# A change to a kernel

A Trainium2 kernel in Tile. Each change is traced through the code before it is run; then its result is given, and at the end why.

## The inputs

From the reference program:

~~~python
D_MODEL = 1024
BATCH = 1
SEQ = 2048
DEPTH = 2
N_MEM = 256
N_MIXERS = 2
N_A = (DEPTH + 1) // 2
N_B = DEPTH // 2
MIX_WIDTH = D_MODEL
MEM_HEADS = 4
MEM_HEAD_DIM = MIX_WIDTH // 4 // MEM_HEADS
MEM_WIDTH = MEM_HEADS * MEM_HEAD_DIM
MIXER_WIDTH = MIX_WIDTH - MEM_WIDTH
GLA_HEADS = 4
GLA_DV = MIXER_WIDTH // GLA_HEADS
GLA_DK = GLA_DV // 2
GLA_HK = GLA_HEADS * GLA_DK
GLA_GATE_RANK = 16
GLA_GATE_TAU = 16.0
GLA_CHUNK = 64
GLA_IN = 2 * GLA_HK + MIXER_WIDTH + GLA_GATE_RANK + MEM_WIDTH + MIX_WIDTH
DIL_GROUPS = ((128, 1), (512, 4), (2048, 16))
DIL_HEADS = 6
DIL_HEAD_DIM = MIXER_WIDTH // DIL_HEADS
DIL_IN = len(DIL_GROUPS) * 3 * MIXER_WIDTH + MEM_WIDTH + MIX_WIDTH
ROPE_THETA = 500000.0
ROPE_DIM = DIL_HEAD_DIM // 4
NORM_EPS = 1e-6
kernel_name = "hybrid_gla_dilated_memxattn"
_drawn_inputs = setup_inputs
def setup_inputs(seed: int = 0) -> dict:
    key = jax.random.key(seed)
    ks = jax.random.split(key, 16)
    f32 = jnp.float32
    nrm = lambda k, shape, scale: jax.random.normal(k, shape, f32) * scale
    return {
        "x": nrm(ks[0], (BATCH, SEQ, D_MODEL), 1.0),
        "mem": nrm(ks[1], (BATCH, N_MEM, D_MODEL), 1.0),
        "mem_norm_w": 1.0 + nrm(ks[2], (D_MODEL,), 0.02),
        "norm_w": 1.0 + nrm(ks[3], (DEPTH, D_MODEL), 0.02),
        "w_memkv": nrm(ks[4], (DEPTH, D_MODEL, 2 * MEM_WIDTH), D_MODEL ** -0.5),
        "w_out": nrm(ks[5], (DEPTH, MIX_WIDTH, D_MODEL), MIX_WIDTH ** -0.5),
        "w_in_a": nrm(ks[6], (N_A, D_MODEL, GLA_IN), D_MODEL ** -0.5),
        "w_gate_up": nrm(ks[7], (N_A, GLA_GATE_RANK, GLA_HK), GLA_GATE_RANK ** -0.5),
        "b_gate": nrm(ks[8], (N_A, GLA_HK), 0.1),
        "gla_norm_w": 1.0 + nrm(ks[9], (N_A, GLA_DV), 0.02),
        "w_in_b": nrm(ks[10], (N_B, D_MODEL, DIL_IN), D_MODEL ** -0.5),
        "final_norm_w": 1.0 + nrm(ks[11], (D_MODEL,), 0.02),
    }
def setup_inputs(seed=0):
    import zlib
    import numpy as np
    out = dict(_drawn_inputs(seed))
    spreads = {}
    factors = {'mem_norm_w': 8.0,
     'norm_w': 3.057,
     'b_gate': 2.872,
     'gla_norm_w': 5.984,
     'final_norm_w': 2.829}
    for name, (base, spread) in spreads.items():
        noise = np.random.default_rng([zlib.crc32(name.encode()), seed]).standard_normal(out[name].shape)
        drawn = base * np.exp(spread * noise) if base else spread * noise
        out[name] = __import__('jax').numpy.asarray(drawn.astype(out[name].dtype))
    for name, factor in factors.items():
        out[name] = (out[name] * factor).astype(out[name].dtype)
    return out
~~~

## The kernel

This version passes the check below. Parts that the changes do not touch are left out, as marked.

~~~python
import math
from contextlib import ExitStack
import concourse.bass as bass
import concourse.tile as tile
from concourse import mybir
F32 = mybir.dt.float32
F32R = mybir.dt.float32r
F16 = mybir.dt.float16
BF16 = mybir.dt.bfloat16
I32 = mybir.dt.int32
AF = mybir.ActivationFunctionType
ALU = mybir.AluOpType
AX = mybir.AxisListType
P = 128
T = 2048
D = 1024
KT = 8
NB = 16
EPS = 1e-6
HA = 4
DK = 96
DV = 192
NMEM = 256
SQ = 2.0 ** -16
SP = 2.0 ** 14
NEG = -3.0e38
GROUPS = ((1, 16), (4, 4), (16, 1))
SWAP = [(i + 16) % 32 for i in range(32)]
def trunk(ctx, tc, a, out):
    nc = tc.nc
    PE, V, A, G, SY = nc.tensor, nc.vector, nc.scalar, nc.gpsimd, nc.sync
    uid = [0]
    def tl(pool, shape, dt, tag):
        uid[0] += 1
        return pool.tile(shape, dt, name=f"{tag}_{uid[0]}", tag=tag)
    def pool(name, bufs=1, side="left", space=None):
        kw = {"space": space} if space is not None else {"side": side}
        return tc.tile_pool(name=name, bufs=bufs, **kw)
    PS = bass.MemoryType.PSUM
# ... lines 40 to 43 left out
    dram = ctx.enter_context(pool("dram", 1, space=bass.MemoryType.DRAM))
    cp = ctx.enter_context(pool("const", 1))
    sp = ctx.enter_context(pool("small", 4))
    stg = ctx.enter_context(pool("stg", 1))
    def bank(p_):
        return tl(p_, [P, 512], F32, p_.name)
    def cload(name, shape, dt=F32, src=None):
        t = tl(cp, shape, dt, name)
        SY.dma_start(t, a[name] if src is None else src)
        return t
# ... lines 54 to 60 left out
    G.memset(one1, 1.0)
    def bcast_row(ap, n):
        return bass.AP(tensor=ap.tensor, offset=ap.offset, ap=[[0, P], [1, n]])
    def pow2(dst_s, dst_inv, src, lo, target):
        e = tl(sp, [P, 1], F32, "p2e")
        V.tensor_scalar(out=e, in0=src, scalar1=lo, scalar2=None, op0=ALU.max)
        V.tensor_scalar(out=e.bitcast(I32), in0=e.bitcast(I32), scalar1=0x7F800000,
                        scalar2=None, op0=ALU.bitwise_and)
        V.tensor_scalar(out=dst_inv, in0=e, scalar1=1.0 / target, scalar2=None, op0=ALU.mult)
        V.reciprocal(dst_s, dst_inv)
    def colsum(src):
        t = bank(ps_tr)
        PE.matmul(t[:, 0:1], ones, src, start=True, stop=True)
        return t[:, 0:1]
    def load_w(wt, srcs, n, invh, staging, tag):
        raw = tl(staging, [P, KT, n], F32, tag) if n <= 256 else tl(staging, [P, KT * 400], F32, tag)[:, :KT * n].rearrange("p (k n) -> p k n", k=KT)
        for c0, ap in srcs:
            m = ap.shape[1]
            v = ap.rearrange("(k p) n -> p k n", p=P)
            for k0 in (0, 4):
                SY.dma_start(raw[:, k0:k0 + 4, c0:c0 + m], v[:, k0:k0 + 4, :])
        rm = tl(sp, [P, 1], F32, "rm")
        V.tensor_reduce(out=rm, in_=raw.rearrange("p k n -> p (k n)"), axis=AX.X,
                        op=ALU.max, apply_absolute_value=True)
        tot = colsum(rm)
        s = tl(sp, [P, 1], F32, "ws")
        inv = tl(cp, [P, 1], F32, f"winv{uid[0]}")
        pow2(s, inv, tot, 2.0 ** -20, 2.0 ** 13)
        A.activation(out=wt[:, 0], in_=raw, func=AF.Copy, scale=s)
        V.scalar_tensor_tensor(out=wt[:, 1], in0=raw, scalar=s, in1=wt[:, 0],
                               op0=ALU.mult, op1=ALU.subtract)
        if invh is not None:
            V.tensor_tensor(out=inv, in0=inv, in1=invh, op=ALU.mult)
        return inv
    def load_w256(ap, invh, wpool, spool=None):
        wt = tl(wpool, [P, 2, KT, 256], F16, "w")
        return wt, load_w(wt, [(0, ap)], 256, invh, spool or stg, "stg")
    def rstd_of(ss, n, dim):
        t = tl(sp, [P, n], F32, f"rs{n}")
        A.activation(out=t, in_=ss, func=AF.Ln, scale=1.0 / dim, bias=eps)
        A.activation(out=t, in_=t, func=AF.Exp, scale=-0.5)
        return t
    def rowss(x, junkp):
        j = tl(junkp, [P, D], BF16, "e")
        ss = tl(sp, [P, 1], F32, "ss")
        A.activation(out=j, in_=x, func=AF.Square, accum_out=ss)
        return ss
    def split_T(src, n, emit):
        for k0 in range(0, n, 4):
            k1 = min(k0 + 4, n)
            t = bank(ps_tr)
            for k in range(k0, k1):
                PE.transpose(t[:, (k - k0) * P:(k - k0 + 1) * P], src[:, k * P:(k + 1) * P], ident)
            emit(k0, k1, t[:, :(k1 - k0) * P])
    def mm3(o, sh, sl, mh, ml, first, last):
        PE.matmul(o, sh, mh, start=first, stop=False)
        PE.matmul(o, sh, ml, start=False, stop=False)
        PE.matmul(o, sl, mh, start=False, stop=last)
    def proj(o, hT, wt, c0, n):
        for k in range(KT):
            mm3(o, hT[:, 0, k, :], hT[:, 1, k, :], wt[:, 0, k, c0:c0 + n], wt[:, 1, k, c0:c0 + n],
                k == 0, k == KT - 1)
    def mem_kv(i, memT, kt_, vm, spools):
        wk = tl(spools[0], [P, KT, 256], F32, "stg")
        SY.dma_start(wk, a["w_memkv"][i, :, 0:256].rearrange("(k p) n -> p k n", p=P))
# ... lines 126 to 138 left out
        V.tensor_copy(vm.rearrange("p a b -> p (a b)"), t)
    def mem_attn(kt_, vm, qm, om, wk, tg):
        qmT = tl(wk, [P, 256], F32, tg[0])
        def emit(k0, k1, t):
            V.tensor_copy(qmT, t)
        split_T(qm, 2, emit)
        den = tl(sp, [P, 4], F32, "mden")
        mx = tl(sp, [P, 4], F32, "mmx")
        ps = []
        for hh in range(2):
            s = bank(ps_g)
            for pr in range(2):
                PE.matmul(s[:, pr * 256:(pr + 1) * 256], qmT[hh * 64:(hh + 1) * 64, pr * P:(pr + 1) * P],
                          kt_[hh * 64:(hh + 1) * 64, pr, :], start=True, stop=True)
            m2 = mx[:, hh * 2:hh * 2 + 2]
            V.tensor_reduce(out=m2, in_=s.rearrange("p (a b) -> p a b", a=2), axis=AX.X, op=ALU.max)
            V.tensor_scalar(out=m2, in0=m2, scalar1=-0.125, scalar2=None, op0=ALU.mult)
            p_ = tl(wk, [P, 512], F32, tg[1 + hh])
            ps.append(p_)
            for pr in range(2):
                j = pr * 2 + hh
                A.activation(out=p_[:, pr * 256:(pr + 1) * 256], in_=s[:, pr * 256:(pr + 1) * 256],
                             func=AF.Exp, scale=0.125, bias=m2[:, pr:pr + 1], accum_out=den[:, j:j + 1])
        o = bank(ps_g)
        for hh in range(2):
            def emit2(k0, k1, t, hh=hh):
                A.activation(out=ps[hh], in_=t, func=AF.Copy)
            split_T(ps[hh], 4, emit2)
            pt = ps[hh]
            for pr in range(2):
                j = pr * 2 + hh
                for m in range(2):
                    PE.matmul(o[:, j * 64:(j + 1) * 64], pt[:, (pr * 2 + m) * P:(pr * 2 + m + 1) * P],
                              vm[:, m, j * 64:(j + 1) * 64], start=m == 0, stop=m == 1)
        V.reciprocal(den, den)
        for j in range(4):
            V.tensor_scalar(out=om[:, j * 64:(j + 1) * 64], in0=o[:, j * 64:(j + 1) * 64],
                            scalar1=den[:, j:j + 1], scalar2=None, op0=ALU.mult)
    def silu(ps, n, inv, neg, dst, wk):
        e = tl(wk, [P, 512], F32, "e")
        for c0 in range(0, n, 512 if len(inv) == 1 else 256):
            j = c0 // 256
            w = min(n, 512) if len(inv) == 1 else 256
            V.tensor_scalar(out=e[:, c0:c0 + w], in0=ps[:, c0:c0 + w], scalar1=neg[j], scalar2=87.0,
                            op0=ALU.mult, op1=ALU.min)
        A.activation(out=e[:, :n], in_=e[:, :n], func=AF.Exp)
        A.activation(out=e[:, :n], in_=e[:, :n], func=AF.Ln, bias=one1)
        A.activation(out=e[:, :n], in_=e[:, :n], func=AF.Exp, scale=-1.0)
        for c0 in range(0, n, 512 if len(inv) == 1 else 256):
            j = c0 // 256
            w = min(n, 512) if len(inv) == 1 else 256
            V.scalar_tensor_tensor(out=dst[:, c0:c0 + w], in0=ps[:, c0:c0 + w], scalar=inv[j],
                                   in1=e[:, c0:c0 + w], op0=ALU.mult, op1=ALU.mult)
    def neg_of(inv):
        t = tl(cp, [P, 1], F32, f"neg{uid[0]}")
        V.tensor_scalar(out=t, in0=inv, scalar1=-1.0, scalar2=None, op0=ALU.mult)
        return t
    x, w_in_a, w_in_b = a["x"], a["w_in_a"], a["w_in_b"]
    hT_d = [tl(dram, [P, 2, KT, P], F16, f"hTd{b}") for b in range(NB)]
    og_d = [tl(dram, [P, 768], F32, f"ogd{b}") for b in range(NB)]
    x1_d = tl(dram, [T, D], F32, "x1d")
    o_d = [[tl(dram, [P, T], F32, f"od{h}_{g}") for g in range(3)] for h in range(6)]
    st_d = [tl(dram, [2, 3, T], F32, f"std{h}") for h in range(6)]
    f_d = [tl(dram, [3, T], F32, f"fd{h}") for h in range(6)]
    kv_d = tl(dram, [2, P, 512], F32, "kvd")
    br_d = [tl(dram, [P, T], F32, f"brd{k}") for k in range(KT)]
    pa_ctx = ctx.enter_context(ExitStack())
    ca = pa_ctx.enter_context(pool("ca", 1))
    wp = pa_ctx.enter_context(pool("wpa", 5))
    sga = pa_ctx.enter_context(pool("sga", 1))
    KT0 = tl(ca, [P, 2, NMEM], F32, "KT0")
    V0 = tl(ca, [P, 2, 256], F32, "V0")
    def norm_w_scaled(i, p_):
        nwb = tl(p_, [P, D], F32, f"nwb{i}")
        SY.dma_start(nwb, bcast_row(a["norm_w"][i], D))
        m = tl(sp, [P, 1], F32, "rm")
        V.tensor_reduce(out=m, in_=nwb, axis=AX.X, op=ALU.max, apply_absolute_value=True)
        s = tl(sp, [P, 1], F32, "ws")
        inv = tl(cp, [P, 1], F32, f"invh{i}")
        pow2(s, inv, m, 2.0 ** -20, 2.0 ** 9)
        V.tensor_scalar(out=nwb, in0=nwb, scalar1=s, scalar2=None, op0=ALU.mult)
        return nwb, inv
    with ExitStack() as c1:
        k0 = c1.enter_context(pool("k0", 1, "right"))
        w1 = c1.enter_context(pool("w1", 1, "right"))
        s1 = c1.enter_context(pool("s1", 1, "right"))
        k1 = c1.enter_context(pool("k1", 2, "right"))
        k2 = c1.enter_context(pool("k2", 1, "right"))
        def load_x(b):
            xt = tl(k1, [P, D], F32, "x")
            SY.dma_start(xt, x[b * P:(b + 1) * P, :])
            return xt
        xts = {0: load_x(0)}
        nw0, invh0 = norm_w_scaled(0, k0)
        def lw1(cols):
            n = sum(c[1] for c in cols)
            wt = tl(w1, [P, 2, KT, n], F16, f"w1_{cols[0][0]}")
            srcs, o = [], 0
            for c0, m in cols:
                srcs.append((o, w_in_a[:, c0:c0 + m]))
                o += m
            return wt, load_w(wt, srcs, n, invh0, s1, "s1")
        wv0, iv0 = lw1([(768, 384), (1536, 16)])
        wv1, iv1 = lw1([(1152, 384)])
        wk_, ik = lw1([(384, 384)])
        wq_, iq = lw1([(0, 384)])
        iqs = tl(cp, [P, 1], F32, "iqs")
        V.tensor_scalar(out=iqs, in0=iq, scalar1=DK ** -0.5, scalar2=None, op0=ALU.mult)
        wgu = tl(k0, [17, 384], F32, "wgu")
        SY.dma_start(wgu[0:16, :], a["w_gate_up"])
        SY.dma_start(wgu[16:17, :], a["b_gate"])
        gnw = tl(ca, [P, DV], F32, "gnw")
        SY.dma_start(gnw, bcast_row(a["gla_norm_w"][0], DV))
        tri = tl(k0, [P, P], F32, "tri")
# ... lines 253 to 260 left out
        for i in range(2):
            t = tl(k0, [P, 512], F32, f"AT{i}")
            G.memset(t, 0.0)
            ATs.append(t)
        S = tl(k1, [DK, HA, DV], F32, "S")
        G.memset(S, 0.0)
        def ga(b):
            xt = xts.pop(b)
            if b + 1 < NB:
                xts[b + 1] = load_x(b + 1)
            r = rstd_of(rowss(xt, k2), 1, D)
            V.scalar_tensor_tensor(out=xt, in0=xt, scalar=r, in1=nw0, op0=ALU.mult, op1=ALU.mult)
            hT = tl(k1, [P, 2, KT, P], F16, "hT")
            def emit(k0, k1_, t):
                hi = hT[:, 0, k0:k1_, :].rearrange("p k n -> p (k n)")
                A.activation(out=hi, in_=t, func=AF.Copy)
                V.tensor_tensor(out=hT[:, 1, k0:k1_, :].rearrange("p k n -> p (k n)"), in0=t, in1=hi,
                                op=ALU.subtract)
            split_T(xt, KT, emit)
            SY.dma_start(hT_d[b], hT)
            return hT
        def pre(b, hT):
            v = tl(k1, [P, 768], F32, "v")
            p0 = bank(ps_mm)
            proj(p0[:, :400], hT, wv0, 0, 400)
            gl = tl(k2, [P, 16], F32, "gl")
            V.tensor_scalar(out=gl, in0=p0[:, 384:400], scalar1=iv0, scalar2=None, op0=ALU.mult)
            A.activation(out=v[:, 0:384], in_=p0[:, :384], func=AF.Copy, scale=iv0)
            t = bank(ps_tr)
            PE.transpose(t[:16, :P], gl, ident)
            glT = tl(k2, [32, P], F32, "glT")
            G.memset(glT, 1.0)
            V.tensor_copy(glT[0:16, :], t[:16, :P])
            z = bank(ps_g)
            PE.matmul(z[:, :384], glT[0:17, :], wgu, start=True, stop=True)
            la = tl(k2, [P, 384], F32, "la")
            A.activation(out=la, in_=z[:, :384], func=AF.Abs)
            A.activation(out=la, in_=la, func=AF.Exp, scale=-1.0)
            A.activation(out=la, in_=la, func=AF.Ln, bias=one1)
            V.scalar_tensor_tensor(out=la, in0=z[:, :384], scalar=0.0, in1=la, op0=ALU.min,
                                   op1=ALU.subtract)
            bb = bank(ps_g)
            PE.matmul(bb[:, :384], tri, la, start=True, stop=True)
            eb = tl(k1, [P, 384], F32, "eb")
            enb = tl(k1, [P, 384], F32, "enb")
            elb = tl(k1, [P, 384], F32, "elb")
            A.activation(out=enb, in_=bb[:, :384], func=AF.Exp, scale=-1.0)
            A.activation(out=eb, in_=bb[:, :384], func=AF.Exp)
            br = bank(ps_g)
            PE.matmul(br[:, :384], rev, la, start=True, stop=True)
            A.activation(out=elb, in_=br[:, :384], func=AF.Exp)
            dc = bank(ps_g)
            for h in range(HA):
                PE.matmul(dc[:DK, 2 * h:2 * h + 2], la[:, h * DK:(h + 1) * DK], ind, start=True, stop=True)
            dec = tl(k1, [DK, 8], F32, "dec")
            A.activation(out=dec, in_=dc[:DK, 0:8], func=AF.Exp)
            p1 = bank(ps_mm)
            proj(p1[:, :384], hT, wv1, 0, 384)
            A.activation(out=v[:, 384:768], in_=p1[:, :384], func=AF.Copy, scale=iv1)
            p2 = bank(ps_mm)
            proj(p2[:, :384], hT, wk_, 0, 384)
            V.scalar_tensor_tensor(out=enb, in0=p2[:, :384], scalar=ik, in1=enb, op0=ALU.mult, op1=ALU.mult)
            V.scalar_tensor_tensor(out=elb, in0=p2[:, :384], scalar=ik, in1=elb, op0=ALU.mult, op1=ALU.mult)
            p3 = bank(ps_mm)
            proj(p3[:, :384], hT, wq_, 0, 384)
            V.scalar_tensor_tensor(out=eb, in0=p3[:, :384], scalar=iqs, in1=eb, op0=ALU.mult, op1=ALU.mult)
            return v, eb, enb, elb, dec
        def gla(b, r, S):
            v, eb, enb, elb, dec = r
            qT = tl(k1, [DK, 512], F32, "qT")
            kT = tl(k1, [DK, 512], F32, "kT")
            for src, dst, on_act in ((enb, kT, True), (eb, qT, False)):
                t = bank(ps_tr)
                for h in range(HA):
                    PE.transpose(t[:DK, h * P:(h + 1) * P], src[:, h * DK:(h + 1) * DK], ident)
                if on_act:
                    A.activation(out=dst, in_=t[:DK, :], func=AF.Copy)
                else:
                    V.tensor_copy(dst, t[:DK, :])
            am = bank(ps_g)
            for h in range(HA):
                PE.matmul(am[:, h * P:(h + 1) * P], kT[:, h * P:(h + 1) * P], qT[:, h * P:(h + 1) * P],
                          start=True, stop=True)
            AT = ATs[b % 2]
            V.copy_predicated(AT.rearrange("p (h i) -> p h i", h=HA),
                              cmask.unsqueeze(1).to_broadcast([P, HA, P]),
                              am.rearrange("p (h i) -> p h i", h=HA))
            Ss = [S]
            for c in range(2):
                Sn = tl(k1, [DK, HA, DV], F32, "S")
                for hp in range(2):
                    t = bank(ps_g)
                    for hh in range(2):
                        h = hp * 2 + hh
                        PE.matmul(t[:DK, hh * DV:(hh + 1) * DV], elb[c * 64:(c + 1) * 64, h * DK:(h + 1) * DK],
                                  v[c * 64:(c + 1) * 64, h * DV:(h + 1) * DV], start=True, stop=True)
                    for hh in range(2):
                        h = hp * 2 + hh
                        V.scalar_tensor_tensor(out=Sn[:, h, :], in0=Ss[-1][:, h, :],
                                               scalar=dec[:, 2 * h + c:2 * h + c + 1],
                                               in1=t[:DK, hh * DV:(hh + 1) * DV], op0=ALU.mult, op1=ALU.add)
                Ss.append(Sn)
                if c == 0:
                    ob = [bank(ps_o), bank(ps_o)]
                    for h in range(HA):
                        o = ob[h // 2][:, (h % 2) * DV:(h % 2 + 1) * DV]
                        PE.matmul(o, AT[:, h * P:(h + 1) * P], v[:, h * DV:(h + 1) * DV], start=True, stop=False)
                        for cc in range(2):
                            PE.matmul(o[cc * 64:(cc + 1) * 64, :],
                                      qT[:, h * P + cc * 64:h * P + (cc + 1) * 64], Ss[cc][:, h, :],
                                      start=False, stop=True)
            ss = tl(sp, [P, 4], F32, "ss4")
            oj = tl(k2, [P, DV], BF16, "oj")
            for h in range(HA):
                A.activation(out=oj, in_=ob[h // 2][:, (h % 2) * DV:(h % 2 + 1) * DV], func=AF.Square,
                             accum_out=ss[:, h:h + 1])
            r4 = rstd_of(ss, 4, DV)
            og = tl(k1, [P, 768], F32, "og")
            for h in range(HA):
                V.scalar_tensor_tensor(out=og[:, h * DV:(h + 1) * DV],
                                       in0=ob[h // 2][:, (h % 2) * DV:(h % 2 + 1) * DV],
                                       scalar=r4[:, h:h + 1], in1=gnw, op0=ALU.mult, op1=ALU.mult)
            SY.dma_start(og_d[b], og)
            return Ss[-1]
        pres = {0: pre(0, ga(0))}
        hT1 = ga(1)
        w2 = []
        wo = []
        for b in range(NB):
            S = gla(b, pres.pop(b), S)
            if b + 1 < NB:
                hTn = ga(b + 2) if b + 2 < NB else None
                pres[b + 1] = pre(b + 1, hT1)
                hT1 = hTn
            if b == 1:
                big = tl(s1, [P, KT * 400], F32, "s1")
                memT = big[:, 0:2048].rearrange("p (k n) -> p k n", k=KT)
                mnw = big[:, 2048:3072]
                SY.dma_start(mnw, bcast_row(a["mem_norm_w"], D))
                for m in range(2):
                    mt = tl(k1, [P, D], F32, "x")
                    SY.dma_start(mt, a["mem"][m * P:(m + 1) * P, :])
                    r = rstd_of(rowss(mt, k2), 1, D)
                    V.scalar_tensor_tensor(out=mt, in0=mt, scalar=r, in1=mnw, op0=ALU.mult, op1=ALU.mult)
                    def emit(k0_, k1_, t, m=m):
                        V.tensor_copy(memT[:, k0_:k1_, m * P:(m + 1) * P], t.rearrange("p (k n) -> p k n", n=P))
                    split_T(mt, KT, emit)
                mem_kv(0, memT, KT0, V0, (stg, sga))
                tk = tl(k2, [P, 2, 256], F32, "e")
                tv = tl(k2, [P, 2, 256], F32, "e2")
                mem_kv(1, memT, tk, tv, (stg, sga))
                SY.dma_start(kv_d[0], tk.rearrange("p a b -> p (a b)"))
                SY.dma_start(kv_d[1], tv.rearrange("p a b -> p (a b)"))
# ... lines 414 to 419 left out
    with ExitStack() as c2:
        wo_p = c2.enter_context(pool("wo", 1, "right"))
        k1 = c2.enter_context(pool("a2k1", 2, "right"))
        k2 = c2.enter_context(pool("a2k2", 1, "right"))
# ... lines 424 to 435 left out
        V.tensor_reduce(out=rm, in_=V0.rearrange("p a b -> p (a b)"), axis=AX.X, op=ALU.max,
                        apply_absolute_value=True)
        tot = colsum(rm)
        V.tensor_reduce(out=bmix, in_=gnw, axis=AX.X, op=ALU.max, apply_absolute_value=True)
        V.tensor_scalar(out=bmix, in0=bmix, scalar1=14.0, scalar2=None, op0=ALU.mult)
        V.tensor_tensor(out=bmix, in0=tot, in1=bmix, op=ALU.max)
        def a2_q(b):
# ... lines 443 to 450 left out
            return hT, om
        def a2_gate(hT):
            sg = tl(k1, [P, D], F32, "sg")
            for gh in range(2):
# ... lines 455 to 467 left out
            return sg, st, cj
        def a2_branch(b, om, sg, st):
            og = tl(k2, [P, 768], F32, "og")
            SY.dma_start(og, og_d[b])
# ... lines 472 to 476 left out
            def emit(k0, k1_, t):
                hi = bT[:, 0, k0:k1_, :].rearrange("p k n -> p (k n)")
                A.activation(out=hi, in_=t, func=AF.Copy)
                V.tensor_tensor(out=bT[:, 1, k0:k1_, :].rearrange("p k n -> p (k n)"), in0=t, in1=hi,
                                op=ALU.subtract)
# ... lines 482 to 503 left out
        hT, om = a2_q(0)
# ... lines 505 to 514 left out
    def vblk(t, g, j):
        nph, nb = GROUPS[g]
        return t.rearrange("p (l f) -> p f l", f=nph)[:, j // nb, (j % nb) * P:(j % nb + 1) * P]
    def perm(t, g):
        return t if g == 0 else t.rearrange("p (l f) -> p f l", f=GROUPS[g][0])
    def gdst(t, g, c):
        if g == 0:
            return t[:, c * 512:(c + 1) * 512]
        f = GROUPS[g][0]
        n = 512 // f
        return t.rearrange("p (f l) -> p f l", f=f)[:, :, c * n:(c + 1) * n]
    cb = ctx.enter_context(pool("cb", 1))
    masks = {}
    for nm, n in (("mw", 256), ("mf", P)):
        masks[nm] = tl(cb, [P, n], F32, nm)
        SY.dma_start(masks[nm], a[nm])
    KT1 = tl(cb, [P, 2, NMEM], F32, "KT1")
    SY.dma_start(KT1.rearrange("p a b -> p (a b)"), kv_d[0])
    V1 = tl(cb, [P, 2, 256], F32, "V1")
    SY.dma_start(V1.rearrange("p a b -> p (a b)"), kv_d[1])
    rope = tl(cb, [64, T], F32, "rope")
    SY.dma_start(rope, a["rope"])
    c3 = ctx.enter_context(ExitStack())
    gk = c3.enter_context(pool("gk", 1))
    bk = c3.enter_context(pool("bk", 2))
    wp = c3.enter_context(pool("wpb", 4))
    c4 = c3.enter_context(ExitStack())
    vp = c4.enter_context(pool("vp", 3))
    qp = c4.enter_context(pool("qp", 2))
    fsc = {}
    def wbase(u):
        return u[1] * 2304 + u[0] * 256
    def load_qk(u):
        base = wbase(u)
        wq, iq = load_w256(w_in_b[:, base:base + 256], invh1, wp)
        wk, ik = load_w256(w_in_b[:, base + 768:base + 1024], invh1, wp)
        sc = tl(cp, [P, 1], F32, f"sc{u}")
        V.tensor_scalar(out=sc, in0=iq, scalar1=ik, scalar2=(128.0 ** -0.5) / (SQ * SQ), op0=ALU.mult,
                        op1=ALU.mult)
        return wq, wk, sc, neg_of(sc)
# ... lines 555 to 558 left out
        V.tensor_scalar(out=f, in0=iv, scalar1=1.0 / (SQ * SP), scalar2=None, op0=ALU.mult)
# ... lines 560 to 580 left out
    def proj_qk(u, i, w_):
        g = u[1]
        qk = []
        for w, nm in ((w_[0], "q"), (w_[1], "k")):
            dst = tl(qp, [P, 2, T], F16, nm)
            qk.append(dst)
            for c in range(4):
                cs = slice(c * 512, (c + 1) * 512)
                t = bank(ps_mm)
                for k in range(KT):
                    mm3(t, w[:, 0, k, i * P:(i + 1) * P], w[:, 1, k, i * P:(i + 1) * P],
                        h2T[:, 0, k, cs], h2T[:, 1, k, cs], k == 0, k == KT - 1)
                sh = tl(bk, [64, 512], F32, "sh")
                V.stream_shuffle(sh[32:64, :], t[0:32, :], SWAP)
                G.tensor_tensor(out=sh[32:64, :], in0=sh[32:64, :], in1=rope[32:64, cs], op=ALU.mult)
                V.tensor_tensor(out=t[0:32, :], in0=t[0:32, :], in1=rope[0:32, cs], op=ALU.mult)
                V.tensor_tensor(out=t[0:32, :], in0=t[0:32, :], in1=sh[32:64, :], op=ALU.add)
                hi = gdst(dst[:, 0, :], g, c)
                A.activation(out=hi, in_=perm(t, g), func=AF.Copy, scale=SQ)
                V.scalar_tensor_tensor(out=gdst(dst[:, 1, :], g, c), in0=perm(t, g), scalar=SQ, in1=hi,
                                       op0=ALU.mult, op1=ALU.subtract)
        return qk
    def attend(u, i, qk, vts, w_):
        hp, g = u
        sc, nsc = w_[2], w_[3]
        nph, nb = GROUPS[g]
        h = hp * 2 + i
        q, k_ = qk
        st = tl(sp, [P, 32], F32, "st")
# ... lines 610 to 674 left out
    def gate_unit(hp, w_):
        wg, ig = w_
        ng = neg_of(ig)
        nm = tl(gk, [32, 3, P], F32, "nm")
        dn = tl(gk, [32, 3, P], F32, "dn")
        for i in range(2):
            for s_, t in ((0, nm), (1, dn)):
                SY.dma_start(t[i * 16:(i + 1) * 16], st_d[hp * 2 + i][s_].rearrange("g (q l) -> q g l", q=16))
        mn = tl(gk, [32, P], F32, "mn")
        V.tensor_tensor(out=mn, in0=nm[:, 0, :], in1=nm[:, 1, :], op=ALU.min)
        V.tensor_tensor(out=mn, in0=mn, in1=nm[:, 2, :], op=ALU.min)
        for g in range(3):
            V.tensor_tensor(out=nm[:, g, :], in0=mn, in1=nm[:, g, :], op=ALU.subtract)
        A.activation(out=nm, in_=nm, func=AF.Exp)
        V.tensor_tensor(out=dn, in0=dn, in1=nm, op=ALU.mult)
        V.tensor_tensor(out=mn, in0=dn[:, 0, :], in1=dn[:, 1, :], op=ALU.add)
        V.tensor_tensor(out=mn, in0=mn, in1=dn[:, 2, :], op=ALU.add)
        V.reciprocal(mn, mn)
        for g in range(3):
            V.scalar_tensor_tensor(out=nm[:, g, :], in0=nm[:, g, :], scalar=fsc[hp, g][0:32, :], in1=mn,
                                   op0=ALU.mult, op1=ALU.mult)
        for i in range(2):
            SY.dma_start(f_d[hp * 2 + i].rearrange("g (q l) -> q g l", q=16), nm[i * 16:(i + 1) * 16])
        for c in range(4):
            for i in range(2):
                h = hp * 2 + i
                cs = slice(c * 512, (c + 1) * 512)
                t = bank(ps_mm)
                for k in range(KT):
                    mm3(t, wg[:, 0, k, i * P:(i + 1) * P], wg[:, 1, k, i * P:(i + 1) * P],
                        h2T[:, 0, k, cs], h2T[:, 1, k, cs], k == 0, k == KT - 1)
                sg = tl(gk, [P, 512], F32, "sg")
                silu(t, 512, [ig], [ng], sg, gk)
                acc = tl(gk, [P, 16, 32], F32, "acc")
                for g in range(3):
                    fb = tl(gk, [P, 16, 32], F32, "fb")
                    src = f_d[h][g, c * 32:(c + 1) * 32]
                    SY.dma_start(fb, bass.AP(tensor=src.tensor, offset=src.offset, ap=[[0, P], [P, 16], [1, 32]]))
                    og = tl(gk, [P, 512], F32, "og")
                    if g == 0:
                        SY.dma_start(og, o_d[h][g][:, cs])
                        V.tensor_tensor(out=acc, in0=og.rearrange("p (l q) -> p q l", q=16), in1=fb, op=ALU.mult)
                    elif g == 1:
                        SY.dma_start(og.rearrange("p (f l) -> p f l", f=4), gdst(o_d[h][g], g, c))
                        ov_ = og.rearrange("p (f l r) -> p r f l", f=4, r=4)
                        fv = fb.rearrange("p (r f) l -> p r f l", f=4)
                        V.tensor_tensor(out=fv, in0=ov_, in1=fv, op=ALU.mult)
                        V.tensor_tensor(out=acc, in0=acc, in1=fb, op=ALU.add)
                    else:
                        SY.dma_start(og.rearrange("p (f l) -> p f l", f=16), gdst(o_d[h][g], g, c))
                        ov_ = og.rearrange("p (q l) -> p q l", q=16)
                        G.tensor_tensor(out=fb, in0=ov_, in1=fb, op=ALU.mult)
                        V.tensor_tensor(out=acc, in0=acc, in1=fb, op=ALU.add)
                sv = sg.rearrange("p (l q) -> p q l", q=16)
                V.tensor_tensor(out=sv, in0=acc, in1=sv, op=ALU.mult)
                SY.dma_start(br_d[h][:, cs], sg)
    def mem_unit():
        wg, ig = load_w256(w_in_b[:, 7936:8192], invh1, wp)
        ng = neg_of(ig)
        wm, im = load_w256(w_in_b[:, 6912:7168], invh1, wp)
        for c in range(4):
            cs = slice(c * 512, (c + 1) * 512)
            onats = [tl(bk, [P, 2, 256], F32, "pm") for _ in range(2)]
            for p_ in range(4):
                u = slice(c * 512 + p_ * P, c * 512 + (p_ + 1) * P)
                t = bank(ps_mm)
                for k in range(KT):
                    mm3(t[:, :256], h2T[:, 0, k, u], h2T[:, 1, k, u], wm[:, 0, k, :], wm[:, 1, k, :],
                        k == 0, k == KT - 1)
                qm = tl(gk, [P, 256], F32, "acc")
                A.activation(out=qm, in_=t[:, :256], func=AF.Copy, scale=im)
                mem_attn(KT1, V1, qm, onats[p_ // 2][:, p_ % 2, :], gk, ("nm", "fb", "og"))
            for pr in range(2):
                t = bank(ps_mm)
                for k in range(KT):
                    mm3(t, wg[:, 0, k, pr * P:(pr + 1) * P], wg[:, 1, k, pr * P:(pr + 1) * P],
                        h2T[:, 0, k, cs], h2T[:, 1, k, cs], k == 0, k == KT - 1)
                sg = tl(gk, [P, 512], F32, "sg")
                silu(t, 512, [ig], [ng], sg, gk)
                t2 = bank(ps_tr)
                for p_ in range(4):
                    PE.transpose(t2[:, p_ * P:(p_ + 1) * P], onats[p_ // 2][:, p_ % 2, pr * P:(pr + 1) * P], ident)
                V.tensor_tensor(out=sg, in0=t2, in1=sg, op=ALU.mult)
                SY.dma_start(br_d[6 + pr][:, cs], sg)
    units = [(hp, g) for hp in range(3) for g in range(3)]
    wv = load_v(units[0])
    wqk = load_qk(units[0])
    vts = proj_v(units[0], wv)
    qk = proj_qk(units[0], 0, wqk)
    for n, u in enumerate(units):
# ... lines 765 to 774 left out
        if not last:
            if u[1] == 0 and u[0] > 0:
                gate_unit(u[0] - 1, gate_w)
            qk = proj_qk(units[n + 1], 0, wqk)
            vts = proj_v(units[n + 1], wv)
    c4.close()
    wr = c3.enter_context(pool("wr", 1))
    wh, wl = [], []
    def load_wo(j, p_):
        raw = tl(stg, [P, KT, 256], F32, "stg")
        SY.dma_start(raw, a["w_out"][1, :, j * 256:(j + 1) * 256].rearrange("(k p) n -> p k n", p=P))
        hi = tl(wr, [P, KT, 256], F32R, f"wh{j}")
        lo = tl(p_, [P, KT, 256], F32R, f"wl{j}")
        A.activation(out=hi, in_=raw, func=AF.Copy)
        V.tensor_tensor(out=lo, in0=raw, in1=hi.bitcast(F32), op=ALU.subtract)
        wh.append(hi)
        wl.append(lo)
    mem_unit()
    for j in range(3):
        load_wo(j, wr)
    gate_unit(2, load_w256(w_in_b[:, 7680:7936], invh1, wp))
    ch.close()
    with ExitStack() as c5:
        f0 = c5.enter_context(pool("f0", 1, "right"))
        f1 = c5.enter_context(pool("f1", 2, "right"))
        load_wo(3, f0)
        fw = tl(f0, [P, D], F32, "fw")
        SY.dma_start(fw, bcast_row(a["final_norm_w"], D))
        x1v = x1_d.rearrange("(b p) d -> b p d", p=P)
        ov = out.rearrange("(b p) d -> b p d", p=P)
        for p_ in range(NB):
            u = slice(p_ * P, (p_ + 1) * P)
            br = tl(f1, [P, KT, P], F32, "br")
            for k in range(KT):
# ... lines 809 to 827 left out
def _constants():
# ... lines 829 to 832 left out
    i = np.arange(P)
    same = (i[:, None] // 64) == (i[None, :] // 64)
    c["tri"] = (same & (i[:, None] <= i[None, :])).astype(f) / f(16)
    c["rev"] = (same & (i[:, None] > i[None, :])).astype(f) / f(16)
    c["ind"] = ((i[:, None] // 64) == np.arange(2)[None, :]).astype(f) / f(16)
    c["cmask"] = (same & (i[:, None] <= i[None, :])).astype(np.int32)
    half = 16
    inv = f(500000.0) ** (-np.arange(half, dtype=f) / f(half))
    tok = np.arange(T)
    ang = tok.astype(f)[None, :] * inv[:, None]
    co, si = np.cos(ang), np.sin(ang)
    c["rope"] = np.concatenate([co, co, -si, si], axis=0).astype(f)
    def mask(qt, kt):
        d = qt[:, None] - kt[None, :]
        return np.where((d >= 0) & (d <= P), f(0), f(NEG)).astype(f)
    c["mf"] = mask(i, i)
    c["mw"] = mask(i + P, np.arange(256))
    return c
_INS = {
    "x": (T, D), "mem": (NMEM, D), "mem_norm_w": (D,), "norm_w": (2, D), "w_memkv": (2, D, 512),
    "w_out": (2, D, D), "w_in_a": (D, 2832), "w_gate_up": (16, 384), "b_gate": (1, 384),
    "gla_norm_w": (1, DV), "w_in_b": (D, 8192), "final_norm_w": (D,),
}
def kernel(**inputs):
# ... lines 857 to 863 left out
    for n, v in data.items():
        arrays[f"in_{n}"] = v
        aps[n] = nc.dram_tensor(f"in_{n}", v.shape, mybir.dt.from_np(v.dtype), kind="ExternalInput").ap()
    out = nc.dram_tensor("out_0", (T, D), F32, kind="ExternalOutput").ap()
# ... lines 868 to 872 left out
~~~

## The check

Each version is built for the chip and then run in the instruction-level simulator with its race detector on. The run must end, and the outputs must be finite and agree with the reference within bounds. A version can fail by a data race, a semaphore race, a deadlock, NaN or inf, wrong values, a read of memory that it has not written, or a refusal by the build. The simulator fills memory that was never written with NaN and refuses most reads of bytes that still belong to an earlier tile. Tile gives a tile its slot at its first write; tiles of one tag take their slots in the order in which the code first writes them, while other ready work may be reordered; a deadlock over slots is found when the kernel is built.

## Change 1, to the kernel above

~~~diff
--- before.py
+++ after.py
@@ -73,7 +73,7 @@
         PE.matmul(t[:, 0:1], ones, src, start=True, stop=True)
         return t[:, 0:1]
     def load_w(wt, srcs, n, invh, staging, tag):
-        raw = tl(staging, [P, KT, n], F32, tag) if n <= 256 else tl(staging, [P, KT * 400], F32, tag)[:, :KT * n].rearrange("p (k n) -> p k n", k=KT)
+        raw = tl(staging, [P, KT, n], F32, tag)
         for c0, ap in srcs:
             m = ap.shape[1]
             v = ap.rearrange("(k p) n -> p k n", p=P)
@@ -199,7 +199,7 @@
     x1_d = tl(dram, [T, D], F32, "x1d")
     o_d = [[tl(dram, [P, T], F32, f"od{h}_{g}") for g in range(3)] for h in range(6)]
     st_d = [tl(dram, [2, 3, T], F32, f"std{h}") for h in range(6)]
-    f_d = [tl(dram, [3, T], F32, f"fd{h}") for h in range(6)]
+    f_d = [tl(dram, [4, 3, 512], F32, f"fd{h}") for h in range(6)]
     kv_d = tl(dram, [2, P, 512], F32, "kvd")
     br_d = [tl(dram, [P, T], F32, f"brd{k}") for k in range(KT)]
     pa_ctx = ctx.enter_context(ExitStack())
@@ -230,20 +230,19 @@
             return xt
         xts = {0: load_x(0)}
         nw0, invh0 = norm_w_scaled(0, k0)
-        def lw1(cols):
-            n = sum(c[1] for c in cols)
-            wt = tl(w1, [P, 2, KT, n], F16, f"w1_{cols[0][0]}")
-            srcs, o = [], 0
-            for c0, m in cols:
-                srcs.append((o, w_in_a[:, c0:c0 + m]))
-                o += m
-            return wt, load_w(wt, srcs, n, invh0, s1, "s1")
-        wv0, iv0 = lw1([(768, 384), (1536, 16)])
-        wv1, iv1 = lw1([(1152, 384)])
-        wk_, ik = lw1([(384, 384)])
-        wq_, iq = lw1([(0, 384)])
-        iqs = tl(cp, [P, 1], F32, "iqs")
-        V.tensor_scalar(out=iqs, in0=iq, scalar1=DK ** -0.5, scalar2=None, op0=ALU.mult)
+        xts[1] = load_x(1)
+        def lw1(c0, n, spool):
+            wt = tl(w1, [P, 2, KT, n], F16, f"w1_{c0}")
+            return wt, load_w(wt, [(0, w_in_a[:, c0:c0 + n])], n, invh0, spool, "stg")
+        wv2, iv2 = lw1(1280, 272, s1)
+        wv0, iv0 = lw1(768, 256, stg)
+        wv1, iv1 = lw1(1024, 256, sga)
+        wk1, ik1 = lw1(512, 256, s1)
+        wqk, iqk = lw1(256, 256, stg)
+        wq0, iq0 = lw1(0, 256, sga)
+        iqs = tl(cp, [P, 2], F32, "iqs")
+        for j, i_ in ((0, iq0), (1, iqk)):
+            V.tensor_scalar(out=iqs[:, j:j + 1], in0=i_, scalar1=DK ** -0.5, scalar2=None, op0=ALU.mult)
         wgu = tl(k0, [17, 384], F32, "wgu")
         SY.dma_start(wgu[0:16, :], a["w_gate_up"])
         SY.dma_start(wgu[16:17, :], a["b_gate"])
@@ -266,8 +265,8 @@
         G.memset(S, 0.0)
         def ga(b):
             xt = xts.pop(b)
-            if b + 1 < NB:
-                xts[b + 1] = load_x(b + 1)
+            if b + 2 < NB:
+                xts[b + 2] = load_x(b + 2)
             r = rstd_of(rowss(xt, k2), 1, D)
             V.scalar_tensor_tensor(out=xt, in0=xt, scalar=r, in1=nw0, op0=ALU.mult, op1=ALU.mult)
             hT = tl(k1, [P, 2, KT, P], F16, "hT")
@@ -279,13 +278,13 @@
             split_T(xt, KT, emit)
             SY.dma_start(hT_d[b], hT)
             return hT
-        def pre(b, hT):
+        def pre_a(hT):
             v = tl(k1, [P, 768], F32, "v")
             p0 = bank(ps_mm)
-            proj(p0[:, :400], hT, wv0, 0, 400)
+            proj(p0[:, :272], hT, wv2, 0, 272)
             gl = tl(k2, [P, 16], F32, "gl")
-            V.tensor_scalar(out=gl, in0=p0[:, 384:400], scalar1=iv0, scalar2=None, op0=ALU.mult)
-            A.activation(out=v[:, 0:384], in_=p0[:, :384], func=AF.Copy, scale=iv0)
+            V.tensor_scalar(out=gl, in0=p0[:, 256:272], scalar1=iv2, scalar2=None, op0=ALU.mult)
+            A.activation(out=v[:, 512:768], in_=p0[:, :256], func=AF.Copy, scale=iv2)
             t = bank(ps_tr)
             PE.transpose(t[:16, :P], gl, ident)
             glT = tl(k2, [32, P], F32, "glT")
@@ -314,17 +313,31 @@
                 PE.matmul(dc[:DK, 2 * h:2 * h + 2], la[:, h * DK:(h + 1) * DK], ind, start=True, stop=True)
             dec = tl(k1, [DK, 8], F32, "dec")
             A.activation(out=dec, in_=dc[:DK, 0:8], func=AF.Exp)
+            return hT, (v, eb, enb, elb, dec)
+        def pre_b(hT, r):
+            v = r[0]
             p1 = bank(ps_mm)
-            proj(p1[:, :384], hT, wv1, 0, 384)
-            A.activation(out=v[:, 384:768], in_=p1[:, :384], func=AF.Copy, scale=iv1)
+            proj(p1[:, 0:256], hT, wv0, 0, 256)
+            A.activation(out=v[:, 0:256], in_=p1[:, 0:256], func=AF.Copy, scale=iv0)
+            proj(p1[:, 256:512], hT, wv1, 0, 256)
+            A.activation(out=v[:, 256:512], in_=p1[:, 256:512], func=AF.Copy, scale=iv1)
+        def scaled(dst, ps, inv):
+            V.scalar_tensor_tensor(out=dst, in0=ps, scalar=inv, in1=dst, op0=ALU.mult, op1=ALU.mult)
+        def pre_c(hT, r):
+            v, eb, enb, elb, dec = r
             p2 = bank(ps_mm)
-            proj(p2[:, :384], hT, wk_, 0, 384)
-            V.scalar_tensor_tensor(out=enb, in0=p2[:, :384], scalar=ik, in1=enb, op0=ALU.mult, op1=ALU.mult)
-            V.scalar_tensor_tensor(out=elb, in0=p2[:, :384], scalar=ik, in1=elb, op0=ALU.mult, op1=ALU.mult)
+            proj(p2[:, 0:256], hT, wk1, 0, 256)
+            scaled(enb[:, 128:384], p2[:, 0:256], ik1)
+            scaled(elb[:, 128:384], p2[:, 0:256], ik1)
+        def pre_d(hT, r):
+            v, eb, enb, elb, dec = r
             p3 = bank(ps_mm)
-            proj(p3[:, :384], hT, wq_, 0, 384)
-            V.scalar_tensor_tensor(out=eb, in0=p3[:, :384], scalar=iqs, in1=eb, op0=ALU.mult, op1=ALU.mult)
-            return v, eb, enb, elb, dec
+            proj(p3[:, 256:512], hT, wqk, 0, 256)
+            scaled(enb[:, 0:128], p3[:, 384:512], iqk)
+            scaled(elb[:, 0:128], p3[:, 384:512], iqk)
+            scaled(eb[:, 256:384], p3[:, 256:384], iqs[:, 1:2])
+            proj(p3[:, 0:256], hT, wq0, 0, 256)
+            scaled(eb[:, 0:256], p3[:, 0:256], iqs[:, 0:1])
         def gla(b, r, S):
             v, eb, enb, elb, dec = r
             qT = tl(k1, [DK, 512], F32, "qT")
@@ -382,23 +395,29 @@
                                        scalar=r4[:, h:h + 1], in1=gnw, op0=ALU.mult, op1=ALU.mult)
             SY.dma_start(og_d[b], og)
             return Ss[-1]
-        pres = {0: pre(0, ga(0))}
-        hT1 = ga(1)
+        pres = {}
+        hs = [ga(0), ga(1)]
+        for b in range(2):
+            pres[b] = pre_a(hs[b])
+        for f in (pre_b, pre_c, pre_d):
+            for b in range(2):
+                f(*pres[b])
         w2 = []
         wo = []
         for b in range(NB):
-            S = gla(b, pres.pop(b), S)
-            if b + 1 < NB:
-                hTn = ga(b + 2) if b + 2 < NB else None
-                pres[b + 1] = pre(b + 1, hT1)
-                hT1 = hTn
+            hT = ga(b + 2) if b + 2 < NB else None
+            S = gla(b, pres.pop(b)[1], S)
+            if hT is not None:
+                pres[b + 2] = pre_a(hT)
+                for f in (pre_b, pre_c, pre_d):
+                    f(*pres[b + 2])
             if b == 1:
-                big = tl(s1, [P, KT * 400], F32, "s1")
-                memT = big[:, 0:2048].rearrange("p (k n) -> p k n", k=KT)
-                mnw = big[:, 2048:3072]
+                memT = tl(s1, [P, KT, NMEM], F32, "stg")
+                mnw = tl(k2, [P, D], F32, "mnw")
                 SY.dma_start(mnw, bcast_row(a["mem_norm_w"], D))
+                mts = tl(sga, [P, 2, D], F32, "stg")
                 for m in range(2):
-                    mt = tl(k1, [P, D], F32, "x")
+                    mt = mts[:, m, :]
                     SY.dma_start(mt, a["mem"][m * P:(m + 1) * P, :])
                     r = rstd_of(rowss(mt, k2), 1, D)
                     V.scalar_tensor_tensor(out=mt, in0=mt, scalar=r, in1=mnw, op0=ALU.mult, op1=ALU.mult)
@@ -528,18 +547,14 @@
     for nm, n in (("mw", 256), ("mf", P)):
         masks[nm] = tl(cb, [P, n], F32, nm)
         SY.dma_start(masks[nm], a[nm])
-    KT1 = tl(cb, [P, 2, NMEM], F32, "KT1")
-    SY.dma_start(KT1.rearrange("p a b -> p (a b)"), kv_d[0])
-    V1 = tl(cb, [P, 2, 256], F32, "V1")
-    SY.dma_start(V1.rearrange("p a b -> p (a b)"), kv_d[1])
-    rope = tl(cb, [64, T], F32, "rope")
+    rope = tl(cb, [P, T // 2], F32, "rope")
     SY.dma_start(rope, a["rope"])
     c3 = ctx.enter_context(ExitStack())
     gk = c3.enter_context(pool("gk", 1))
     bk = c3.enter_context(pool("bk", 2))
     wp = c3.enter_context(pool("wpb", 4))
     c4 = c3.enter_context(ExitStack())
-    vp = c4.enter_context(pool("vp", 3))
+    vp = c4.enter_context(pool("vp", 2))
     qp = c4.enter_context(pool("qp", 2))
     fsc = {}
     def wbase(u):
@@ -590,11 +605,15 @@
                 for k in range(KT):
                     mm3(t, w[:, 0, k, i * P:(i + 1) * P], w[:, 1, k, i * P:(i + 1) * P],
                         h2T[:, 0, k, cs], h2T[:, 1, k, cs], k == 0, k == KT - 1)
-                sh = tl(bk, [64, 512], F32, "sh")
-                V.stream_shuffle(sh[32:64, :], t[0:32, :], SWAP)
-                G.tensor_tensor(out=sh[32:64, :], in0=sh[32:64, :], in1=rope[32:64, cs], op=ALU.mult)
-                V.tensor_tensor(out=t[0:32, :], in0=t[0:32, :], in1=rope[0:32, cs], op=ALU.mult)
-                V.tensor_tensor(out=t[0:32, :], in0=t[0:32, :], in1=sh[32:64, :], op=ALU.add)
+                sh = tl(bk, [P, 512], F32, "sh")
+                r0 = 64 * (c // 2)
+                rc = rope[r0:r0 + 32, (c % 2) * 512:(c % 2 + 1) * 512]
+                rs = rope[r0 + 32:r0 + 64, (c % 2) * 512:(c % 2 + 1) * 512]
+                sw = sh[r0 + 32:r0 + 64, :]
+                V.stream_shuffle(sw, t[0:32, :], SWAP)
+                G.tensor_tensor(out=sw, in0=sw, in1=rs, op=ALU.mult)
+                V.tensor_tensor(out=t[0:32, :], in0=t[0:32, :], in1=rc, op=ALU.mult)
+                V.tensor_tensor(out=t[0:32, :], in0=t[0:32, :], in1=sw, op=ALU.add)
                 hi = gdst(dst[:, 0, :], g, c)
                 A.activation(out=hi, in_=perm(t, g), func=AF.Copy, scale=SQ)
                 V.scalar_tensor_tensor(out=gdst(dst[:, 1, :], g, c), in0=perm(t, g), scalar=SQ, in1=hi,
@@ -694,7 +713,9 @@
             V.scalar_tensor_tensor(out=nm[:, g, :], in0=nm[:, g, :], scalar=fsc[hp, g][0:32, :], in1=mn,
                                    op0=ALU.mult, op1=ALU.mult)
         for i in range(2):
-            SY.dma_start(f_d[hp * 2 + i].rearrange("g (q l) -> q g l", q=16), nm[i * 16:(i + 1) * 16])
+            fv = f_d[hp * 2 + i].rearrange("c g (q l) -> g q c l", q=16)
+            for g in range(3):
+                SY.dma_start(fv[g], nm[i * 16:(i + 1) * 16, g, :].rearrange("q (c l) -> q c l", c=4))
         for c in range(4):
             for i in range(2):
                 h = hp * 2 + i
@@ -703,32 +724,34 @@
                 for k in range(KT):
                     mm3(t, wg[:, 0, k, i * P:(i + 1) * P], wg[:, 1, k, i * P:(i + 1) * P],
                         h2T[:, 0, k, cs], h2T[:, 1, k, cs], k == 0, k == KT - 1)
-                sg = tl(gk, [P, 512], F32, "sg")
+                sg = tl(bk, [P, 512], F32, "sg")
                 silu(t, 512, [ig], [ng], sg, gk)
-                acc = tl(gk, [P, 16, 32], F32, "acc")
-                for g in range(3):
-                    fb = tl(gk, [P, 16, 32], F32, "fb")
-                    src = f_d[h][g, c * 32:(c + 1) * 32]
-                    SY.dma_start(fb, bass.AP(tensor=src.tensor, offset=src.offset, ap=[[0, P], [P, 16], [1, 32]]))
-                    og = tl(gk, [P, 512], F32, "og")
-                    if g == 0:
-                        SY.dma_start(og, o_d[h][g][:, cs])
-                        V.tensor_tensor(out=acc, in0=og.rearrange("p (l q) -> p q l", q=16), in1=fb, op=ALU.mult)
-                    elif g == 1:
-                        SY.dma_start(og.rearrange("p (f l) -> p f l", f=4), gdst(o_d[h][g], g, c))
-                        ov_ = og.rearrange("p (f l r) -> p r f l", f=4, r=4)
-                        fv = fb.rearrange("p (r f) l -> p r f l", f=4)
-                        V.tensor_tensor(out=fv, in0=ov_, in1=fv, op=ALU.mult)
-                        V.tensor_tensor(out=acc, in0=acc, in1=fb, op=ALU.add)
-                    else:
-                        SY.dma_start(og.rearrange("p (f l) -> p f l", f=16), gdst(o_d[h][g], g, c))
-                        ov_ = og.rearrange("p (q l) -> p q l", q=16)
-                        G.tensor_tensor(out=fb, in0=ov_, in1=fb, op=ALU.mult)
-                        V.tensor_tensor(out=acc, in0=acc, in1=fb, op=ALU.add)
+                fb = tl(gk, [P, 3, 16, 32], F32, "fb")
+                src = f_d[h][c, 0, :]
+                SY.dma_start(fb.rearrange("p g q l -> p (g q l)"),
+                             bass.AP(tensor=src.tensor, offset=src.offset, ap=[[0, P], [1, 1536]]))
+                og = tl(bk, [P, 3, 512], F32, "og")
+                SY.dma_start(og[:, 0, :], o_d[h][0][:, cs])
+                SY.dma_start(og[:, 1, :].rearrange("p (f l) -> p f l", f=4), gdst(o_d[h][1], 1, c))
+                SY.dma_start(og[:, 2, :].rearrange("p (f l) -> p f l", f=16), gdst(o_d[h][2], 2, c))
+                G.tensor_tensor(out=fb[:, 2], in0=og[:, 2, :].rearrange("p (q l) -> p q l", q=16),
+                                in1=fb[:, 2], op=ALU.mult)
+                V.tensor_tensor(out=fb[:, 0], in0=og[:, 0, :].rearrange("p (l q) -> p q l", q=16),
+                                in1=fb[:, 0], op=ALU.mult)
+                f1v = fb[:, 1].rearrange("p (r f) l -> p r f l", f=4)
+                V.tensor_tensor(out=f1v, in0=og[:, 1, :].rearrange("p (f l r) -> p r f l", f=4, r=4),
+                                in1=f1v, op=ALU.mult)
+                acc = fb[:, 0]
+                V.tensor_tensor(out=acc, in0=acc, in1=fb[:, 1], op=ALU.add)
+                V.tensor_tensor(out=acc, in0=acc, in1=fb[:, 2], op=ALU.add)
                 sv = sg.rearrange("p (l q) -> p q l", q=16)
                 V.tensor_tensor(out=sv, in0=acc, in1=sv, op=ALU.mult)
                 SY.dma_start(br_d[h][:, cs], sg)
-    def mem_unit():
+    def mem_unit(mc, mk):
+        KT1 = tl(mc, [P, 2, NMEM], F32, "KT1")
+        SY.dma_start(KT1.rearrange("p a b -> p (a b)"), kv_d[0])
+        V1 = tl(mc, [P, 2, 256], F32, "V1")
+        SY.dma_start(V1.rearrange("p a b -> p (a b)"), kv_d[1])
         wg, ig = load_w256(w_in_b[:, 7936:8192], invh1, wp)
         ng = neg_of(ig)
         wm, im = load_w256(w_in_b[:, 6912:7168], invh1, wp)
@@ -741,15 +764,15 @@
                 for k in range(KT):
                     mm3(t[:, :256], h2T[:, 0, k, u], h2T[:, 1, k, u], wm[:, 0, k, :], wm[:, 1, k, :],
                         k == 0, k == KT - 1)
-                qm = tl(gk, [P, 256], F32, "acc")
+                qm = tl(mk, [P, 256], F32, "qm")
                 A.activation(out=qm, in_=t[:, :256], func=AF.Copy, scale=im)
-                mem_attn(KT1, V1, qm, onats[p_ // 2][:, p_ % 2, :], gk, ("nm", "fb", "og"))
+                mem_attn(KT1, V1, qm, onats[p_ // 2][:, p_ % 2, :], mk, ("qmT", "mp", "mpt"))
             for pr in range(2):
                 t = bank(ps_mm)
                 for k in range(KT):
                     mm3(t, wg[:, 0, k, pr * P:(pr + 1) * P], wg[:, 1, k, pr * P:(pr + 1) * P],
                         h2T[:, 0, k, cs], h2T[:, 1, k, cs], k == 0, k == KT - 1)
-                sg = tl(gk, [P, 512], F32, "sg")
+                sg = tl(bk, [P, 512], F32, "sg")
                 silu(t, 512, [ig], [ng], sg, gk)
                 t2 = bank(ps_tr)
                 for p_ in range(4):
@@ -783,20 +806,23 @@
     def load_wo(j, p_):
         raw = tl(stg, [P, KT, 256], F32, "stg")
         SY.dma_start(raw, a["w_out"][1, :, j * 256:(j + 1) * 256].rearrange("(k p) n -> p k n", p=P))
-        hi = tl(wr, [P, KT, 256], F32R, f"wh{j}")
+        hi = tl(p_, [P, KT, 256], F32R, f"wh{j}")
         lo = tl(p_, [P, KT, 256], F32R, f"wl{j}")
         A.activation(out=hi, in_=raw, func=AF.Copy)
         V.tensor_tensor(out=lo, in0=raw, in1=hi.bitcast(F32), op=ALU.subtract)
         wh.append(hi)
         wl.append(lo)
-    mem_unit()
-    for j in range(3):
+    cm = c3.enter_context(ExitStack())
+    mem_unit(cm.enter_context(pool("mc", 1)), cm.enter_context(pool("mk", 2)))
+    for j in range(2):
         load_wo(j, wr)
     gate_unit(2, load_w256(w_in_b[:, 7680:7936], invh1, wp))
+    cm.close()
     ch.close()
     with ExitStack() as c5:
         f0 = c5.enter_context(pool("f0", 1, "right"))
         f1 = c5.enter_context(pool("f1", 2, "right"))
+        load_wo(2, f0)
         load_wo(3, f0)
         fw = tl(f0, [P, D], F32, "fw")
         SY.dma_start(fw, bcast_row(a["final_norm_w"], D))
@@ -841,7 +867,8 @@
     tok = np.arange(T)
     ang = tok.astype(f)[None, :] * inv[:, None]
     co, si = np.cos(ang), np.sin(ang)
-    c["rope"] = np.concatenate([co, co, -si, si], axis=0).astype(f)
+    tab = np.concatenate([co, co, -si, si], axis=0)
+    c["rope"] = np.concatenate([tab[:, :T // 2], tab[:, T // 2:]], axis=0).astype(f)
     def mask(qt, kt):
         d = qt[:, None] - kt[None, :]
         return np.where((d >= 0) & (d <= P), f(0), f(NEG)).astype(f)
~~~

### Trace

**Step 1. The hunks.**
- `load_w`: `raw` becomes `[P, KT, n]` F32 for every n.
- `f_d`: `[3, T]` becomes `[4, 3, 512]`, same bytes.
- `xts[1]` is loaded early. The staging tiles of the six weight tiles come from pools `s1`, `stg`, `sga`, all with tag "stg". `iqs` has two columns.
- `ga` prefetches b+2. `pre` splits into `pre_a..pre_d`.
- The block loop runs `ga(b+2)` before `gla(b)`. `memT`, `mnw`, `mts` replace `big` and the "x" tiles.
- `rope` is `[P, 1024]`; `KT1`, `V1` leave `cb`; `vp` goes from 3 to 2.
- `proj_qk` uses partitions 64 to 127 for c = 2, 3.
- `gate_unit`: new `f_d` writes, one `fb` `[P,3,16,32]`, one `og` `[P,3,512]` in `bk`, `sg` in `bk`.
- `mem_unit` uses new pools `mc`, `mk`; `load_wo` puts `hi` in `p_`, and j = 2 moves to `f0`.
- `_constants`: the rope table is folded.

**Step 2. Are the weight columns mapped right?** From the old code: q is columns 0..383, k 384..767, v 768..1535, gate 1536..1551. `wv2` = 1280..1551 gives v 512..767 plus 16 gate columns at 256..271; the code writes `v[:, 512:768]` and reads `p0[:, 256:272]`. `wv0` = 768..1023 goes to v 0..255 and `wv1` = 1024..1279 to v 256..511. `wk1` = 512..767 is k 128..383, written to `enb[:, 128:384]` and `elb` alike. `wqk` = 256..511 is q 256..383, then k 0..127; it lands at `p3[:, 256:512]`, so `p3[:, 384:512]` is k 0..127 with `iqk`, and `p3[:, 256:384]` is q with `iqs[:, 1:2]`. `wq0` fills q 0..255 with `iqs[:, 0:1]`. Every column of v, enb, elb and eb is covered once.

**Step 3. Two groups in one bank.** `proj(p1[:, 0:256]...)` closes, then `proj(p1[:, 256:512]...)` opens with start=True. The Trainium skill's PSUM page says the start clears bits over the whole bank, not data, so the closed first half survives. Could ScalarE read the first half while TensorE writes the second? Both are one tile and one bank, and Tile serialises any same-bank pair of two engines within a tensor. `p3` has the same shape. Width 512 fp32 is exactly one bank.

**Step 4. Slots of "x" and "hT" (`k1`, 2 bufs).** x0 and x1 are loaded. `ga(0)` writes x2 first in code, before x0's last read. Does x0's release need x2? It needs `rowss`, the scaling by `nw0` and the transposes in `split_T`, none of which touch x2. `nw0`'s DMA precedes in code. So x2 waits and then proceeds. `ga(1)`: x3 waits on x1, likewise free. Loop b=0: `ga(2)` pops x2 and loads x4. b=12: `ga(14)`, no load. b=13: `ga(15)` pops x15, loaded in `ga(13)`. b=14: None.
hT0 and hT1 hold both slots until `pre_d(0)` and `pre_d(1)`, which precede `ga(2)` in code. At b=5, hT7 takes hT5's slot, whose readers ended with `pre_d(5)` in trip 3. No cycle.

**Step 5. Slots of v, eb, enb, elb, dec.** Sets 0 and 1 are live. `pre_a(hT2)` comes after `gla(0)`, which is set 0's last reader. `pre_a` for both blocks runs before `pre_b`, but `gl`, `glT`, `la` (1 buf) are consumed inside `pre_a`. `S` is handled as before within `gla`.

**Step 6. Staging.** Each `raw` is read by its reduce, activation and subtract before the next load of the same pool. The "stg" slot in `s1` is sized by n=272, 8704 bytes; `memT` is 8192. At b=1, `mts` in `sga` has its last read in the transposes of m=1, and `mem_kv(0, ..., (stg, sga))` follows. `memT` lives in `s1`, which `mem_kv` is not given. `mnw` is DMA-written before its read. Lines 126 to 138 and 414 to 419 are left out; nothing is concluded on them.
Space: w1 is 1552 columns before (400 + 3·384) and after (272 + 5·256). `s1` falls from 12800 to 8704 and `k2` gains 4096 for `mnw`, so it balances but for small tiles in `cp`.

**Step 7. Rope.** `tab` is `[64, T]`; rows 0..63 hold tokens 0..1023, rows 64..127 hold 1024..2047. c=0: r0=0, columns 0:512. c=1: 512:1024. c=2: r0=64, columns 0:512. c=3: r0=64, 512:1024. `rc` is cosine rows 64..95 and `rs` is sine rows 96..127, correct. Legality: `stream_shuffle` writes 32 partitions at 96 from PSUM 0..31; the skill's GPSIMD page allows any-quadrant routing for at most 32 active partitions. `G.tensor_tensor` has both operands at r0+32 in SBUF. The VectorE ops have one PSUM and one SBUF input, so the two-SBUF-quadrant hazard does not apply. The rows of `sh` that are read are exactly those written.

**Step 8. `f_d`.** The write gives f[c][g][q][l] = nm[q, g, 32c + l]. The read starts at `f_d[h][c, 0, :]` and takes 1536 contiguous elements, which are g, q, l of that c. The old read took offset 32c, stride 128, run 32: the same values. The SBUF side keeps q on dim 0. All 4·3·16·32 = 6144 elements are written by three DMAs before the reads, and the read names the same tensor and range.

**Step 9. The combine.** `og[:, 0]`, `[:, 1]`, `[:, 2]` each get a DMA with the old views. GpSimd writes `fb[:, 2]` from SBUF; VectorE writes `fb[:, 0]` and `fb[:, 1]` with the old permutations, then adds in place into `fb[:, 0]`. The cross-engine read of `fb[:, 2]` is a tracked dependency. The next trip's `fb` DMA waits for the slot. `sg` and `og` with two bufs have one live tile each per trip. Whether `attend` also uses those tags in `bk` is not printed.

**Step 10. Space and slots later.** `gk`: four 2048 tiles give way to 6144, −2048. `bk`: +12288 +4096. `cb`: −4096 −4096. Net +6144, less one `vp` slot, whose size is in the hidden `proj_v`. Memory-unit phase: `wr` falls from 57344 to 32768, `mc`+`mk` add 4096+12288. The last phase moves 24576 bytes from `wr` to `f0` after `ch.close()`. The totals cannot be formed.
Does `vp` at 2 deadlock? `proj_v(units[n+1], wv)` is called at the trip's end; the tile count per unit is hidden, so this stays open.

**Step 11. Pool order and `wh`.** `cm` is opened above `wr` and closed before `c3`; `mc` and `mk` have no user afterwards. `load_wo` runs 0, 1, 2, 3, so `wh` and `wl` keep their order. `mk` tags "qm", "qmT", "mp", "mpt" are distinct, so `ps` holds two separate tiles. `KT1` and `V1` are loaded inside `mem_unit` before use.

**Step 12. Weighing.** No printed line leads to a fault. The riskiest new access is the x2 load in `ga(0)` with both slots live; it is closed because x0's release depends only on `rowss`, the scaling and `split_T(xt, KT, emit)`. What remains is the hidden size and count behind `vp` and total space. The forecast is a pass.

Verdict before the run: it passes the check (chance of passing: 83 in 100).

### Result

The version passed the check.

## Why change 1 passed

A near version deadlocked:

~~~text
DeadlockException: Deadlock detected!
Tile stg_288_1416 (needed by I-1417, InstDMACopy from kernel.py::125) is waiting for a slot of tag 'stg' of pool 'stg' (bufs=1); all of that tag's slots are held by stg_282_1374.
Tile stg_289_1418 (needed by I-1419, InstDMACopy from kernel.py::127) is waiting for a slot of tag 'stg' of pool 'sga' (bufs=1); all of that tag's slots are held by stg_283_1376.
Tile x_270_1332 (needed by I-1333, InstDMACopy from kernel.py::420) is waiting for a slot of tag 'x' of pool 'k1' (bufs=2); all of that tag's slots are held by x_186_759, x_227_1044.
[cut]
~~~

From that version to this one:

~~~diff
--- before.py
+++ after.py
@@ -416,6 +416,7 @@
                 mnw = tl(k2, [P, D], F32, "mnw")
                 SY.dma_start(mnw, bcast_row(a["mem_norm_w"], D))
+                mts = tl(sga, [P, 2, D], F32, "stg")
                 for m in range(2):
-                    mt = tl(k1, [P, D], F32, "x")
+                    mt = mts[:, m, :]
                     SY.dma_start(mt, a["mem"][m * P:(m + 1) * P, :])
                     r = rstd_of(rowss(mt, k2), 1, D)
~~~

The tightest place is the memory block at b == 1. With `xts[b + 2] = load_x(b + 2)`, `ga(2)` has loaded x4 and `ga(3)` x5, so both "x" slots of `k1` hold blocks that only `ga(4)` and `ga(5)` read, later in the code. The passing kernel prefetched one block: after `ga(3)` only x4 was waiting, and one slot was left for `mt`.

The near version still wrote `mt = tl(k1, [P, D], F32, "x")`. The message shows x_270_1332 waiting for slots held by x_186_759 and x_227_1044, likely x4 and x5. `ga(4)` likely cannot run ahead to free x4: its `rowss` writes tag "e" of `k2` (`j = tl(junkp, [P, D], BF16, "e")`), whose first writes go in code order, behind the "e" tile of `rowss(mt, k2)`, which needs `mt`. The two "stg" waits likely follow, since `mem_kv` needs `memT`, built from `mt`.

The rule, slots at first write in code order within a tag, is from the check; the full slots are from the message. `mts = tl(sga, [P, 2, D], F32, "stg")` takes 8192 bytes, the size of the 256-column raw tile, whose readers in `load_w` have finished, and precedes the `mem_kv` calls that are given `sga`.

On a chip. No chip run of this version is shown, and a pass in the simulator leaves that open.

The trace in hindsight. The forecast was right, but the closing reason missed the tightest place. Step 6 noted that `mts` sits in `sga` with its last read before `mem_kv`, yet did not count the "x" slots at b == 1, where x4 and x5 fill both. Step 4 followed the tag only through the `ga` calls, and step 12 named the x2 load as riskiest. The sums recount: 1552 columns both ways, 12800 to 8704, +6144, 57344 to 32768. The pass settles, for the build and simulator, step 10's doubts about space and `vp` at 2, and step 9's about tags in `attend`. Steps 6, 9 and 10 rested partly on left-out lines.

To carry over. When a prefetch goes from one block to two in a pool of two slots, list every other tile of that tag between a load and its reader, and check whether the reader needs another tag, such as a junk tile, that the inserted block must write first.
